# A change to a kernel

A Trainium2 kernel in raw Bass. Each change is traced through the code before it is run; then its result is given, and at the end why.

## The inputs

From the reference program:

~~~python
D_MODEL = 1024
BATCH = 1
SEQ = 512
DEPTH = 1
GRID_W = 64
N_MEM = 256
HEAD_DIM = 64
MIX_WIDTH = D_MODEL
POOL_WIDTH = MIX_WIDTH // 4
POOL_WINDOWS = (2, 4, 8, 16)
POOL_GROUP = POOL_WIDTH // len(POOL_WINDOWS)
MLSTM_WIDTH = MIX_WIDTH // 4
MLSTM_HEADS = MLSTM_WIDTH // HEAD_DIM
MLSTM_CHUNK = 128
MLSTM_CONV = 5
ATTN_Q_WIDTH = MIX_WIDTH // 2
ATTN_Q_HEADS = ATTN_Q_WIDTH // HEAD_DIM
ATTN_KV_HEADS = ATTN_Q_HEADS // 4
ATTN_KV_WIDTH = ATTN_KV_HEADS * HEAD_DIM
Q_BLOCK = 128
ROPE_THETA = 10000.0
IN_SPLITS = (POOL_WIDTH, MLSTM_WIDTH, MLSTM_WIDTH, MLSTM_WIDTH, MLSTM_WIDTH,
             2 * MLSTM_HEADS, 2 * MLSTM_HEADS, ATTN_Q_WIDTH, ATTN_KV_WIDTH, ATTN_KV_WIDTH)
IN_COLS = sum(IN_SPLITS)
CA_HEADS = 4
CA_WIDTH = D_MODEL // 2
CA_HEAD_DIM = CA_WIDTH // CA_HEADS
N_EXPERTS = 16
EC_CAPACITY_FACTOR = 2
D_FF_EXPERT = 2 * D_MODEL
EPS = 1e-6
F32 = jnp.float32
CTX_LEN = 256
MLA_HEADS = 8
MLA_NOPE = 64
MLA_ROPE = 32
MLA_V = 64
Q_LORA = 256
KV_LORA = 128
def setup_inputs(seed=0):
    out = dict(first_inputs(seed))
    for name, value in second_inputs(seed + 1).items():
        if name != "x":
            out[name + "_2"] = value
    return out
def setup_inputs(seed=0):
    import zlib
    import numpy as np
    out = dict(_drawn_inputs(seed))
    spreads = {}
    factors = {'mlstm_norm_g': 3.433,
     'q_norm_g': 8.0,
     'k_norm_g': 8.0,
     'norm_mem_g': 5.406,
     'ctx_2': 5.752,
     'b_mod_2': 8.0,
     'norm_g_2': 8.0,
     'g_cq_2': 8.0,
     'w_uq_2': 5.453,
     'g_ckv_2': 8.0,
     'rpb_2': 55.545}
    for name, (base, spread) in spreads.items():
        noise = np.random.default_rng([zlib.crc32(name.encode()), seed]).standard_normal(out[name].shape)
        drawn = base * np.exp(spread * noise) if base else spread * noise
        out[name] = jnp.asarray(drawn.astype(out[name].dtype))
    for name, factor in factors.items():
        out[name] = (out[name] * factor).astype(out[name].dtype)
    return out
~~~

## The kernel

This version passes the check below. Parts that the changes do not touch are left out, as marked.

~~~python
import math
from contextlib import ExitStack
import numpy as np
import concourse.bass as bass
from concourse import mybir
F32 = mybir.dt.float32
F32R = mybir.dt.float32r
ACT = mybir.ActivationFunctionType
ALU = mybir.AluOpType
AX = mybir.AxisListType.X
P = 128
D = 1024
KD = D // P
S = 512
# ... lines 15 to 28 left out
CA_H, CA_HD = 4, 128
# ... lines 30 to 36 left out
MLA_H, NOPE, ROPE = 8, 64, 32
QK_MLA = NOPE + ROPE
Q_LORA, KV_LORA = 256, 128
NA_H, NA_KR, NA_KC = 8, 8, 16
ROPE_THETA = 10000.0
BANK = 512
NBANK = 8
SLOT = 4096
# ... lines 45 to 83 left out
    def at(self, g):
        return self.psum[:, g % NBANK, :]
    def acquire(self, pe, g):
        if g >= NBANK:
            pe.wait_ge(self.free_sem[g % NBANK], g // NBANK)
    def filled(self, ins, g):
        ins.then_inc(self.full_sem[g % NBANK], 1)
    def full(self, eng, g):
        eng.wait_ge(self.full_sem[g % NBANK], g // NBANK + 1)
    def release(self, ins, g):
        ins.then_inc(self.free_sem[g % NBANK], 1)
    def drained(self, eng, g):
        eng.wait_ge(self.free_sem[g % NBANK], g // NBANK + 1)
def build(nc, a, out):
    ctx = ExitStack()
    pe, act, dve, pool, sp = nc.tensor, nc.scalar, nc.vector, nc.gpsimd, nc.sync
    with ctx:
        sems = {}
        def sem(name):
            if name not in sems:
                sems[name] = ctx.enter_context(nc.semaphore(name))
            return sems[name]
        def sb(name, cols, parts=P):
            return ctx.enter_context(nc.sbuf_tensor(name, [parts, cols], F32))
        psum = ctx.enter_context(nc.psum_tensor("psum", [P, NBANK, BANK], F32))
        B = Banks(nc, ctx, psum)
        ring_at = -(-nc.sbuf_base // 32) * 32
        ring = sb("ring", NSLOT * SLOT)
        x_flat = sb("x_res", T * D)
        hn_flat = sb("hn", T * D)
        W = sb("work_area", 10304)
        x_at = 4 * NSLOT * SLOT + ring_at
        hn_at, W_at = x_at + 4 * T * D, x_at + 8 * T * D
        def rounded(name, o, *dims, base=ring_at):
            return nc.alloc_sbuf_tensor_at(name, [P, *dims], F32R, offset=base + 4 * o)
        const = sb("const_sb", C_COS + NTOK)
        fill = sb("fill", 240)
        small = sb("small", SMALL)
# ... lines 122 to 129 left out
        def cut(base, o, *dims, parts=P):
            n = int(np.prod(dims))
            v = base[0:parts, o:o + n]
            if len(dims) == 2:
                v = v.rearrange("p (a b) -> p a b", a=dims[0])
            if len(dims) == 3:
                v = v.rearrange("p (a b c) -> p a b c", a=dims[0], b=dims[1])
            return v
        def slot(s):
            return ring[:, s * SLOT:(s + 1) * SLOT]
        ident = const[:, C_ID:C_ID + P]
# ... lines 141 to 154 left out
        stat = sm(64)
# ... lines 156 to 167 left out
        def link(ins):
            n_dve[0] += 1
            ins.then_inc(dve_step, 1)
            dve.wait_ge(dve_step, n_dve[0])
# ... lines 172 to 177 left out
        blk_lo = [rounded(f"block_lo{i}", i * SLOT, SLOT) for i in range(2)]
        w_hi = rounded("w_hi", 2 * SLOT, KD, BANK)
        w_in = [cut(slot(i), 0, KD, BANK) for i in (0, 1, 1, 0)]
# ... lines 181 to 183 left out
        ca_wkv = ring[:, 4 * SLOT:6 * SLOT].rearrange("p (k c) -> p k c", k=KD)
        mem = cut(slot(6), 0, 2, D)
        memT = cut(slot(6), 2048, KD, N_MEM)
        kT_ca = cut(W, 0, CA_H, N_MEM)
        v_ca = cut(W, 1024, 2, CA_H * CA_HD)
        hT, hT_lo = cut(slot(7), 0, KD, S), rounded("hT_lo", 7 * SLOT, KD, S)
        hT_hi = rounded("hT_hi", 3 * SLOT, KD, S)
        four = 4 * SLOT
# ... lines 192 to 224 left out
        gate_row = W[:, 9264:9264 + D]
        w_mod = [slot(i)[:, 0:3 * D] for i in (0, 1, 2, 3, 2, 3, 2, 3)]
        mod_sum = [W[:, 2048:2048 + 3 * D], W[:, 5120:5120 + 2 * D]]
        gate_lin = [W[0:1, 7168 + j * BANK:7168 + (j + 1) * BANK] for j in range(2)]
        sq_q = cut(ring, four, T, AT_H, HD)
        w_out = ring[:, 0:2 * SLOT].rearrange("p (k c) -> p k c", k=KD)
        ca_wq = cut(slot(2), 0, KD, CA_H * CA_HD)
        ca_wo = cut(slot(3), 0, CA_H, D)
        rope_t = [cut(W, 9264 + i * 256, AT_H, HD // 2) for i in range(2)]
        p_at = [slot(6)[:, 2048 + i * S:2048 + (i + 1) * S] for i in range(4)]
# ... lines 235 to 241 stand in the diff
        top8 = W[0:N_EXP, 4096:4096 + CAP]
        ctx_n = cut(W, 4160, 2, D)
        hcT = cut(W, 6656, KD, CTX)
        xsT = cut(W, 0, KD, P)
        silu_g = cut(W, 1024, 2, BANK)
        hid = cut(W, 2048, 2, BANK)
# ... lines 248 to 253 left out
        h2T, h2_lo = cut(slot(3), 0, KD, S), rounded("h2_lo", 3 * SLOT, KD, S)
        h2_hi = rounded("h2_hi", 4 * SLOT, KD, S)
        hc_lo = rounded("hc_lo", 5 * SLOT, KD, CTX)
        hc_hi = rounded("hc_hi", 5 * SLOT + 2048, KD, CTX)
        ckv_hi = rounded("ckv_hi", 2 * SLOT + 2048, KD, 160)
        cq_hi = rounded("cq_hi", 2 * SLOT, KD, Q_LORA)
        part_hi = rounded("part_hi", 2 * SLOT, 4, KD, P)
        square_junk, dve_junk = slot(6)[:, 0:D], slot(6)[:, D:2 * D]
        g_row = slot(6)[:, 2048:2048 + D]
        oaT = cut(slot(6), 0, 4, S)
        kT_mla = cut(ring, 6 * SLOT + 2048, MLA_H, NTOK, parts=QK_MLA)
        q_tok = cut(slot(2), 0, T, MLA_H, QK_MLA)
        ckv = cut(hn_flat, 0, KT2, KV_LORA + ROPE)
# ... lines 267 to 278 left out
        kbT = cut(ring, 6 * SLOT + 2048, 4, NTOK)
        vb = cut(ring, 6 * SLOT + 5120, KT2, NA_H * HD)
# ... lines 281 to 283 left out
        woa, woa_lo = cut(ring, 6 * SLOT + 2048, 4, D), rounded("woa_lo", 6 * SLOT + 2048, 4, D)
        wob, wob_lo = cut(slot(3), 0, 4, D), rounded("wob_lo", 3 * SLOT, 4, D)
        wab_hi = [rounded(f"wab_hi{i}", 6144 + i * 1024, 4, 2 * P, base=W_at) for i in range(2)]
        oa_hi, oa_lo = rounded("oa_hi", 0, 4, S, base=hn_at), rounded("oa_lo", 6 * SLOT, 4, S)
        ob_hi, ob_lo = rounded("ob_hi", 7 * SLOT + 2048, 4, S), rounded("ob_lo", 2048, 4, S, base=hn_at)
        yT, yT_lo = cut(W, 2048, KD, S), rounded("yT_lo", 2048, KD, S, base=W_at)
        sgb, yT_hi = cut(slot(5), 0, KD, S), rounded("yT_hi", 5 * SLOT, KD, S)
# ... lines 291 to 295 left out
        g_fin = W[:, D:2 * D]
        na_dram = nc.dram_tensor("na_scratch", [NA_H * (2 * NA_KR - 1), GRID_W, GRID_W], F32, kind="Internal").ap()
        def copy(eng, o, i, scale=None, bias=None):
            if eng is act:
# ... lines 300 to 304 left out
                return act.activation(o, i, ACT.Identity, **kw)
            if scale is None and bias is None:
                return dve.tensor_copy(o, i)
            if scale is None:
                return dve.tensor_scalar(o, i, bias, None, ALU.add)
# ... lines 310 to 315 stand in the diff
            squared, mean_ready, root_ready = sem("rows_squared"), sem("mean_ready"), sem("root_ready")
            norms[0] += 1
            norms[1] += tiles
            turn, rows = norms
            def on_act(junk=None):
# ... lines 321 to 324 left out
                act.activation(rt, ms, ACT.Sqrt).then_inc(root_ready, 1)
# ... lines 326 to 333 left out
        def add_norm(groups, src, dst, mark, arrived=None):
# ... lines 335 to 338 left out
            ss, ms, rt, rs = (stat[:, i * 8:i * 8 + T] for i in range(4))
            def on_act():
                for t in range(T):
# ... lines 342 to 347 left out
                    act.activation(rt[:, t:t + 1], ms[:, t:t + 1], ACT.Sqrt).then_inc(root_ready, 1)
            def on_dve():
                for t in range(T):
                    for n, g in enumerate(groups[2 * t:2 * t + 2]):
                        o = x_sb[:, t, n * BANK:(n + 1) * BANK]
# ... lines 353 to 355 left out
                    dve.tensor_scalar(ms[:, t:t + 1], ss[:, t:t + 1], 1.0 / D, EPS, ALU.mult, ALU.add).then_inc(mean_ready, 1)
# ... lines 357 to 360 left out
        def three_passes(g, o, w, x, weights_move=False):
            pairs = []
            for k in range(w[0].shape[1]):
                (wh, wl), (xh, xl) = ([half[:, k, :] for half in v] for v in (w, x))
                for a_, b_ in ((wh, xh), (wh, xl), (wl, xh)):
                    pairs.append((b_, a_) if weights_move else (a_, b_))
            B.filled(product(g, o, pairs), g)
        def turn_tiles(groups, src, mark, tiles=range(T)):
            for t, half in ((t, half) for t in tiles for half in range(2)):
# ... lines 370 to 372 left out
                for k in range(4):
                    ins = pe.transpose(B.at(g)[:, k * P:(k + 1) * P], src[:, t, (4 * half + k) * P:(4 * half + k + 1) * P], ident)
# ... lines 375 to 388 left out
        def transpose_rows(groups, src, tiles):
            per = BANK // (tiles * P)
            for i, g in enumerate(groups):
                B.acquire(pe, g)
                for k in range(i * per, (i + 1) * per):
                    for t in range(tiles):
                        o = ((k - i * per) * tiles + t) * P
                        ins = pe.transpose(B.at(g)[:, o:o + P], src[:, t, k * P:(k + 1) * P], ident)
                B.filled(ins, g)
        def drain_rows(eng, groups, tiles, dst, scale=None, bias=None):
            per = BANK // (tiles * P)
# ... lines 400 to 424 left out
        def attention(name, heads, segs, q_at, k_at, v_at, dv, pbuf, ptbuf, o_out, ready, bias=None, besides={}):
# ... lines 426 to 431 left out
            tmp_max = lambda i: stat[:, 32 + 2 * (i % 4):34 + 2 * (i % 4)]
            neg_max = lambda i: stat[:, 40 + i % 4:41 + i % 4]
            sums = lambda i: stat[:, 44 + 2 * (i % 4):46 + 2 * (i % 4)]
            recip = lambda i: stat[:, 52 + 2 * (i % 4):54 + 2 * (i % 4)]
            turned = lambda c, j: ptbuf[(c % sets) * len(heads[0]) + j]
            last_out = gid["O", len(heads) - 1][0]
            def on_pe():
                for s, n in ready:
                    pe.wait_ge(s, n)
                for kind, i in order:
# ... lines 442 to 447 left out
                    elif kind == "T":
                        pe.wait_ge(normed, i + 1)
                        for n, g in enumerate(gs):
                            B.acquire(pe, g)
                            for kt in range(4 * n, min(4 * n + 4, nkt)):
                                ins = pe.transpose(B.at(g)[:, (kt % 4) * P:(kt % 4 + 1) * P],
                                                   pbuf[i % np_][:, kt * P:(kt + 1) * P], ident)
# ... lines 455 to 466 left out
            def on_act():
                for kind, i in order:
# ... lines 469 to 485 left out
                    elif kind == "T":
# ... lines 487 to 489 left out
                        for n, g in enumerate(gs):
                            m = min(4, nkt - 4 * n)
                            B.full(act, g)
                            B.release(act.activation(turned(c, j)[:, 4 * n:4 * n + m, qt * P:(qt + 1) * P],
                                                     B.at(g)[:, 0:m * P].rearrange("p (k q) -> p k q", k=m),
                                                     ACT.Identity), g)
# ... lines 496 to 539 left out
        g_columns = B.take(1)
        hn_mix = sem("hn_mix")
        norm1_act, norm1_dve = add_norm([], x_sb, hn, hn_mix, arrived=[sem("x_in0"), sem("x_in1")])
# ... lines 543 to 546 left out
        def first_turns_pe():
            pe.wait_ge(sem("const_in"), 16)
# ... lines 549 to 586 left out
        in_parts = [(0, c * P, P, c * P, None) for c in range(4)]
# ... lines 588 to 590 left out
        in_rounded, in_split = sem("in_rounded"), sem("in_split")
        hT_split = sem("hT_split")
        def round_in_part(i):
            b, c, n, o, used = in_parts[i]
# ... lines 595 to 597 left out
            act.activation(w_hi[:, :, o:o + n], w_in[b][:, :, c:c + n], ACT.Identity).then_inc(in_rounded, 1)
        def rest_of_in_parts(lo, hi):
            for i in range(lo, hi):
                b, c, n, o, _ = in_parts[i]
                pool.wait_ge(in_rounded, i + 1)
                pool.tensor_tensor(w_in_lo[b][:, :, c:c + n], w_in[b][:, :, c:c + n],
                                   w_hi[:, :, o:o + n].bitcast(F32), ALU.subtract).then_inc(in_split, 1)
        def in_part(i):
            b, c, n, o, _ = in_parts[i]
            pe.wait_ge(in_split, i + 1)
# ... lines 608 to 619 left out
        def hT_split_act():
            for g in g_h1:
                B.drained(act, g)
            act.activation(hT_hi[:], hT, ACT.Identity).then_inc(sem("hT_rounded"), 1)
        def hT_split_dve():
            dve.wait_ge(sem("hT_rounded"), 1)
            B.full(dve, g_gate[0])
            dve.tensor_tensor(hT_lo[:], hT, hT_hi[:].bitcast(F32), ALU.subtract).then_inc(hT_split, 1)
# ... lines 628 to 641 left out
        def gate_act():
            g = g_gate[0]
            B.full(act, g)
            B.drained(act, g_columns[0])
            act.activation(gi, B.at(g)[0:8, :], ACT.Identity, bias=gate_bias[:, 0:1])
            B.release(copy(act, gf, B.at(g)[64:72, :], None, gate_bias[:, 1:2]), g)
        def project_act():
# ... lines 649 to 657 left out
            for t, g in enumerate(g_akv):
                B.full(act, g)
                act.activation(ak[:, t], B.at(g)[:, 0:128].rearrange("p (h d) -> p h d", h=2),
                               ACT.Identity).then_inc(sem("ak"), 1)
# ... lines 662 to 678 left out
        def pool_dve():
# ... lines 680 to 689 left out
            for c, lo, hi, s in ((0, 0, 64, p1[0:64, 0, w]), (0, 64, 128, p2[64:128, 0, w]),
                                 (1, 0, 64, p3[0:64, w]), (1, 64, 128, p1[64:128, 1, w])):
                link(dve.tensor_tensor(d_pool[lo:hi, c, :], s, inv_n[lo:hi, c, :], ALU.mult))
                dve.tensor_tensor(d_pool[lo:hi, c, :], d_pool[lo:hi, c, :], upad[lo:hi, c, w],
                                  ALU.subtract).then_inc(sem("pooled"), 1)
# ... lines 695 to 747 left out
        def gate_columns_act():
# ... lines 749 to 751 left out
            act.activation(gcols[:, 0:2], v[:, 0:2], ACT.Identity).then_inc(sem("gate_columns"), 1)
# ... lines 753 to 763 left out
        def silu_c_act():
            B.drained(act, g_columns[0])
# ... lines 766 to 884 left out
        def mlstm_act():
            act.wait_ge(sem("gate_columns"), 1)
            for h in range(ML_H):
                for d, g in enumerate(g_mm[h]):
# ... lines 889 to 894 left out
                    for i in range(T):
                        o = slice(i * P, S) if d == 0 else slice(0, (i + 1) * P)
# ... lines 897 to 901 left out
        def mlstm_values_act(h):
            for d, g in enumerate(g_mo[h]):
                B.full(act, g)
                v = B.at(g)[:, 0:T * V_MOVE].rearrange("p (t e) -> p t e", t=T)
                act.activation((hsum, htmp)[d][:, :, h, :], v[:, :, 0:HD], ACT.Identity).then_inc(sem("ml_values"), 1)
                B.release(act.activation(ml_den[:, 0, d, :, h], v[:, :, HD], ACT.Identity), g)
# ... lines 908 to 910 left out
        def mlstm_pool():
            for h in range(ML_H):
                for d in range(2):
# ... lines 914 to 916 left out
                    pool.affine_select(out=v, in_=v, pattern=[[0, T], [sign, P]], compare_op=ALU.is_ge, fill=0.0,
                                       base=0, channel_multiplier=-sign).then_inc(sem(f"ml_masked{d}"), 1)
        def mlstm_weights_dve(h):
            for d in range(2):
                dve.wait_ge(sem(f"ml_masked{d}"), h + 1)
                for i, g in enumerate(g_ms[h]):
                    o = slice(i * P, S) if d == 0 else slice(0, (i + 1) * P)
# ... lines 924 to 947 left out
        def mlstm_norm_pool():
# ... lines 949 to 959 left out
            rs = stat[:, 16:32].rearrange("p (t h) -> p t h", t=T).unsqueeze(3).to_broadcast([P, T, ML_H, HD])
            pool_link(pool.tensor_tensor(hsum, hsum, rs, ALU.mult))
            pool.tensor_tensor(flat, flat, sig_o, ALU.mult).then_inc(sem("y_mlstm"), 1)
        def mlstm_mean_dve():
            dve.wait_ge(sem("ml_squares"), 1)
            link(dve.tensor_reduce(stat[:, 0:16].rearrange("p (t h) -> p t h", t=T), htmp, AX, ALU.add))
            dve.tensor_scalar(stat[:, 16:32], stat[:, 0:16], 1.0 / HD, EPS, ALU.mult, ALU.add).then_inc(sem("head_means"), 1)
        def mlstm_root_act():
            act.wait_ge(sem("head_means"), 2)
            act.activation(stat[:, 0:16], stat[:, 16:32], ACT.Sqrt).then_inc(sem("head_roots"), 1)
        def mlstm_recip_dve():
            dve.wait_ge(sem("head_roots"), 2)
            dve.reciprocal(stat[:, 16:32], stat[:, 0:16]).then_inc(sem("ml_recip"), 1)
        def mlstm_out_pe():
            pe.wait_ge(sem("y_mlstm"), 1)
            transpose_rows(g_mlT, hsum.rearrange("p t h d -> p t (h d)"), T)
        def mlstm_out_drain(eng):
            drain_rows(eng, g_mlT, T, ymixT[:, 2:4, :])
        def rope_pairs(v, heads):
# ... lines 979 to 982 left out
            for t in range(T):
# ... lines 984 to 987 left out
                link(dve.tensor_tensor(even[:, t], even[:, t], t1, ALU.subtract))
# ... lines 989 to 994 left out
        def heads_dve():
# ... lines 996 to 998 left out
            for v, heads, gn, o, name in head_groups:
                sq = sq_q[:, :, 0:heads, :]
                link(dve.tensor_tensor(sq, v, v, ALU.mult))
                link(dve.tensor_reduce(stat[:, o:o + T * heads].rearrange("p (t h) -> p t h", t=T), sq, AX, ALU.add))
            means = stat[:, 0:N_HEAD_ROWS]
# ... lines 1004 to 1007 left out
            for v, heads, gn, o, name in head_groups:
                rs = stat[:, o:o + T * heads].rearrange("p (t h) -> p t h", t=T).unsqueeze(3).to_broadcast([P, T, heads, HD])
# ... lines 1010 to 1015 left out
        def heads_act():
            act.wait_ge(sem("head_means"), 1)
            means = stat[:, 0:N_HEAD_ROWS]
            act.activation(means, means, ACT.Sqrt).then_inc(sem("head_roots"), 1)
        def heads_pe():
            pe.wait_ge(sem("roped"), 1)
            for i, g in enumerate(g_qT):
                B.acquire(pe, g)
                for t in range(T):
                    ins = pe.transpose(B.at(g)[:, t * P:(t + 1) * P], aq[:, t, 2 * i:2 * i + 2, :].rearrange("p g d -> p (g d)"), ident)
# ... lines 1026 to 1029 left out
            for t in range(T):
                ins = pe.transpose(B.at(g)[:, t * P:(t + 1) * P], ak[:, t].rearrange("p h d -> p (h d)"), ident)
# ... lines 1032 to 1039 left out
        half = lambda h: slice((h // 4) * HD, (h // 4 + 1) * HD)
        attn_pe, attn_act, attn_dve, g_attn_end = attention(
# ... lines 1042 to 1046 left out
        g_mlT = B.take(2)
        g_out1 = B.take(2 * T)
        def add_product_pe(groups, lhs, rhs, chunks):
            for i, g in enumerate(groups):
                t, n = i // 2, i % 2
                B.acquire(pe, g)
                B.filled(product(g, B.at(g), [(lhs(k)[:, t * P:(t + 1) * P], rhs(k)[:, n * BANK:(n + 1) * BANK])
                                              for k in range(chunks)]), g)
        def out1_pe():
            pe.wait_ge(sem("w_out_in"), 16 * 3)
            for g in (*g_pool, *g_mlT, g_attn_end):
                B.drained(pe, g)
            add_product_pe(g_out1, lambda k: ymixT[:, k, :], lambda k: w_out[:, k, :], KD)
        hn_mem = sem("hn_mem")
        norm2_act, norm2_dve = add_norm(g_out1, x_sb, hn_ca, hn_mem)
        g_gate_row = B.take(2)
        g_mod = B.take(1)
        g_h2 = B.take(KD)
        g_modT = B.take(1)
        g_qca = B.take(CA_H)
        def qca_pe():
            pe.wait_ge(sem("ca_wq_in"), 16)
            for g in g_h2:
                B.drained(pe, g)
            for h, g in enumerate(g_qca):
                B.acquire(pe, g)
                B.filled(product(g, B.at(g), [(ca_wq[:, k, h * CA_HD:(h + 1) * CA_HD], hT[:, k, :]) for k in range(KD)]), g)
# ... lines 1074 to 1092 stand in the diff
        g_logitT = B.take(1)
        g_h3 += B.take(2)
        hn_ctx = sem("hn_ctx")
        normc_act, normc_dve = rms_rows(ctx_n, ctx_n, 2, D, hn_ctx)
        hT_junk = cut(W, 6656, 2, D)
# ... lines 1098 to 1102 left out
        def route_pe():
# ... lines 1104 to 1118 left out
            for t in range(T):
                ins = pe.transpose(B.at(g)[:, t * N_EXP:(t + 1) * N_EXP], logitsT[:, t * P:(t + 1) * P], ident[0:N_EXP, 0:N_EXP])
# ... lines 1121 to 1124 left out
            for t in range(T):
                ins = pe.transpose(B.at(g)[0:N_EXP, t * P:(t + 1) * P], aff[:, t, :], ident)
# ... lines 1127 to 1131 left out
            for t in range(T):
                ins = pe.transpose(B.at(g)[:, t * N_EXP:(t + 1) * N_EXP], slotT[:, t * P:(t + 1) * P], ident[0:N_EXP, 0:N_EXP])
# ... lines 1134 to 1149 left out
        def route_dve():
# ... lines 1151 to 1157 left out
            link(dve.tensor_reduce(stat[:, 32:36], v, AX, ALU.max))
            B.release(dve.tensor_tensor(aff, v, stat[:, 32:36].unsqueeze(2).to_broadcast([P, T, N_EXP]), ALU.subtract), g)
            dve.wait_ge(sem("exp_logits"), 1)
            link(dve.tensor_reduce(stat[:, 36:40], aff, AX, ALU.add))
            link(dve.reciprocal(stat[:, 40:44], stat[:, 36:40]))
            dve.tensor_tensor(aff, aff, stat[:, 40:44].unsqueeze(2).to_broadcast([P, T, N_EXP]), ALU.mult).then_inc(sem("aff"), 1)
# ... lines 1164 to 1176 left out
            B.release(dve.tensor_scalar(slot_of, B.at(g)[:, 0:T * N_EXP].rearrange("p (t e) -> p t e", t=T), 1.0, None,
                                        ALU.subtract), g)
# ... lines 1179 to 1192 left out
            q = i - KD
            return w_down[bass.ds(expert, 1), q * 512:(q + 1) * 512, :].rearrange("e (j p) d -> p (e j) d", p=P)
        def piece_target(s, i):
            return slot(s) if i < KD else slot(s).rearrange("p (j d) -> p j d", j=4)
# ... lines 1197 to 1203 stand in the diff
                    sp.dma_start(ctx_n, a["ctx_2"][0].rearrange("(t p) d -> p t d", p=P)).then_inc(sem("ctx_in"), 16)
                for i in slots:
                    load_piece(0, i, i)
            with sp.Fori(0, PAIRS - 1) as p:
                for n in range(AHEAD, PIECES + AHEAD):
# ... lines 1209 to 1222 left out
        def experts_pe():
            for g in before_experts:
                B.drained(pe, g)
            with pe.Fori(0, PAIRS) as p:
# ... lines 1227 to 1234 left out
                for t in range(T):
                    ins = pe.transpose(psum[:, 7, t * P:(t + 1) * P], selg[:, t, :], ident)
# ... lines 1237 to 1239 left out
                for e in range(2):
                    for k in range(KD):
                        w = piece(12 * e + k, p)
                        for c in range(4):
                            for h in range(2):
                                ins = pe.matmul(psum[h * 64:(h + 1) * 64, c, :], xsT[:, k, e * CAP:(e + 1) * CAP],
                                                w[:, (2 * c + h) * BANK:(2 * c + h + 1) * BANK],
                                                start=(k == 0), stop=(k == KD - 1), skip_group_check=True)
                        ins.then_inc(slot_free[(12 * e + k) % NSLOT], 1)
                    for b in range(2):
                        pe.wait_ge(hid_ready, 4 * p + 2 * e + b + 1)
                        for j in range(4):
                            ins = pe.transpose(psum[:, TURN[b], j * P:(j + 1) * P], hid[:, b, j * P:(j + 1) * P], ident)
                        ins.then_inc(hidT_full, 1)
                    for q in range(4):
# ... lines 1255 to 1260 left out
                        for j in range(4):
                            for n in range(2):
                                ins = pe.matmul(psum[n * 64:(n + 1) * 64, 6, :], hidT[b][:, j, h, :],
                                                w[:, j, n * BANK:(n + 1) * BANK], start=(q == 0 and j == 0),
# ... lines 1265 to 1268 left out
                for i, bank in enumerate(ADD_BANKS):
                    t, n = i // 2, i % 2
                    pe.matmul(psum[:, bank, :], selgT[:, t * P:(t + 1) * P], ypair[:, n * BANK:(n + 1) * BANK],
# ... lines 1272 to 1279 left out
        def experts_act():
            with act.Fori(0, PAIRS) as p:
                act.wait_ge(xsT_full, 2 * p + 1)
                v = psum[:, GATHER[0], :].rearrange("p (k c) -> p k c", k=4)
                for k in range(4):
                    ins = act.activation(xsT[:, k, :], v[:, k, :], ACT.Identity, scale=gain["norm_ffn_g"][:, k:k + 1])
                ins.then_inc(xsT_sb[0], 1)
                for e in range(2):
# ... lines 1288 to 1291 left out
                    act.activation(hidT[0].rearrange("p j h c -> p (j h c)"), psum[:, TURN[0], :],
                                   ACT.Identity).then_inc(hidT_sb[0], 1)
                    y_done(act, p, e)
                    for n in range(2):
                        act.activation(ypair[e * 64:(e + 1) * 64, n * BANK:(n + 1) * BANK], psum[n * 64:(n + 1) * 64, 6, :],
                                       ACT.Identity).then_inc(y_sb, 1)
        def experts_dve():
            link(dve.memset(stat[:, 0:1], 0.0))
            dve.memset(stat[:, 1:2], 0.0).then_inc(added, 1)
            iota = const[:, C_IOTA:C_IOTA + CAP]
            with dve.Fori(0, PAIRS) as p:
# ... lines 1303 to 1305 left out
                for t in range(T):
                    for e in range(2):
                        o = slice(e * CAP, (e + 1) * CAP)
# ... lines 1309 to 1325 left out
                for i, bank in enumerate(ADD_BANKS):
                    t, n = i // 2, i % 2
                    o = x_sb[:, t, n * BANK:(n + 1) * BANK]
# ... lines 1329 to 1331 left out
        blocks = [(w2, C2["ckv"], 160), (w2, C2["cq"], Q_LORA), (w2, C2["za"], BANK)]
        blocks += [(w2, C2[n], BANK) for n in ("kb", "qb", "zb", "vb")]
        blocks += [(w2, C2[n] + j * BANK, BANK) for j in range(2) for n in ("ga", "gb")]
        BLOCK = dict(ckv=0, cq=1, za=2, kb=3, qb=4, zb=5, vb=6, g=7)
# ... lines 1336 to 1344 left out
        parts = [(BLOCK["ckv"], 0, 160, ckv_hi), (BLOCK["cq"], 0, Q_LORA, cq_hi)]
# ... lines 1346 to 1348 left out
        PART = dict(ckv=0, cq=1, za=2, kb=6, qb=10, zb=14, vb=18, g=22)
        w_rounded, w_split = sem("w_rounded"), sem("w_split")
        def round_part(i, used=None):
            b, c, n, high = parts[i]
            act.wait_ge(block_loaded[b % 2], 16 * (b // 2 + 1))
            if used is not None:
                B.full(act, used)
            act.activation(high[:], block_view(b)[:, :, c:c + n], ACT.Identity).then_inc(w_rounded, 1)
        def rest_of_parts(lo, hi):
            for i in range(lo, hi):
                b, c, n, high = parts[i]
                pool.wait_ge(w_rounded, i + 1)
                pool.tensor_tensor(block_lo(b)[:, :, c:c + n], block_view(b)[:, :, c:c + n],
                                   high[:].bitcast(F32), ALU.subtract).then_inc(w_split, 1)
# ... lines 1363 to 1369 left out
                src, c0, n = blocks[b]
                if b >= 2:
                    B.full(sp, last_of_block[b - 2])
                sp.dma_start(block_view(b), src[:, c0:c0 + n].rearrange("(k p) c -> p k c", p=P)).then_inc(block_loaded[b % 2], 16)
        hn_x2 = sem("hn_x2")
# ... lines 1375 to 1380 stand in the diff
                else:
                    act.wait_ge(sem("xg"), t + 1)
# ... lines 1383 to 1392 stand in the diff
                pool.wait_ge(added, 2 * T * (PAIRS - 1) + 2 * t + 3)
                pool.tensor_tensor(hn[:, t, :], x_sb[:, t, :], g_row, ALU.mult).then_inc(sem("xg"), 1)
        def two_norms_dve():
            dve.wait_ge(sem("g_row_in"), 16)
            dve.wait_ge(added, 2 * T * PAIRS + 1)
# ... lines 1398 to 1402 left out
            link(dve.tensor_scalar(means2[:, 0:T], sums2[:, 0:T], 1.0 / D, EPS, ALU.mult, ALU.add))
            link(dve.reciprocal(recips2[:, 0:T], means2[:, 0:T]))
            link(dve.tensor_tensor(means2[:, T:], sums2[:, T:], recips2[:, 0:T], ALU.mult))
            dve.tensor_scalar(means2[:, T:], means2[:, T:], 1.0 / D, EPS, ALU.mult, ALU.add).then_inc(sem("x_means"), 1)
# ... lines 1407 to 1418 left out
        def ctx_split(eng):
            if eng is act:
                act.activation(hc_hi[:], hcT, ACT.Identity).then_inc(sem("hc_rounded"), 1)
            else:
                eng.wait_ge(sem("hc_rounded"), 1)
                eng.tensor_tensor(hc_lo[:], hcT, hc_hi[:].bitcast(F32), ALU.subtract).then_inc(sem("hc_split"), 1)
        def x2_split(eng):
            tile = lambda v, t: v[:, :, t * P:(t + 1) * P]
            for t in range(T + 1):
                if t < T:
                    drain_tiles(eng, g_x2[2 * t:2 * t + 2], tile(h2T, t), mod[:, KD:, 0], mod[:, 0:KD, 0])
                    if eng is act:
                        for g in g_x2[2 * t:2 * t + 2]:
                            B.drained(act, g)
                        act.activation(tile(h2_hi, t), tile(h2T, t), ACT.Identity).then_inc(h2_rounded, 1)
                        if t == 1:
                            round_part(PART["cq"])
                if eng is dve and t >= 1:
                    dve.wait_ge(h2_rounded, t)
                    dve.tensor_tensor(tile(h2_lo, t - 1), tile(h2T, t - 1), tile(h2_hi, t - 1).bitcast(F32),
                                      ALU.subtract).then_inc(h2_split, 1)
# ... lines 1440 to 1446 left out
        last_of_block.update({BLOCK["ckv"]: g_ckv[-1], BLOCK["cq"]: g_cq[-1], BLOCK["za"]: g_za[-1]})
        def mla_in_pe():
            for i, (name, groups, n) in enumerate((("ckv", g_ckv, 160), ("cq", g_cq, Q_LORA))):
                w = part(PART[name])
                for t, g in enumerate(groups):
                    pe.wait_ge(*((h2_split, t + 1) if t < T else (sem("hc_split"), 1)))
                    B.acquire(pe, g)
                    three_passes(g, B.at(g)[:, 0:n], w, tokens(t), weights_move=True)
            channels_pe("za", g_za)
        def channels_pe(name, groups):
            for c, g in enumerate(groups):
                w = part(PART[name] + c)
                B.acquire(pe, g)
                three_passes(g, B.at(g), w, h2)
        norm_kv_act, norm_kv_dve = rms_rows(ckv[:, :, 0:KV_LORA], ckv[:, :, 0:KV_LORA], KT2, KV_LORA, sem("ckv_n"))
        norm_q_act, norm_q_dve = rms_rows(cq, cq, T, Q_LORA, sem("cq_n"))
        def mla_in_act():
            for t, g in enumerate(g_ckv):
                B.full(act, g)
                B.release(copy(act, ckv[:, t, :], B.at(g)[:, 0:160]), g)
            for c in range(2):
                round_part(PART["za"] + c, g_ckv[-1])
# ... lines 1469 to 1474 left out
            for c in range(2, 4):
                round_part(PART["za"] + c, g_cq[-1])
# ... lines 1477 to 1482 left out
        def rotate_halves(v, cos, sin, done=None):
# ... lines 1484 to 1490 left out
            link(dve.tensor_tensor(x1, x1, t1, ALU.subtract))
            return dve.tensor_tensor(x2, x2, t0, ALU.add)
        cos2, sin2 = (const[:, c:c + 64].rearrange("p (t a f) -> p t a f", t=T, a=2) for c in (C_COS2, C_SIN2))
        def mla_in_dve():
            norm_kv_dve()
            kr = ckv[:, 0:T, KV_LORA:].rearrange("p t (a x f) -> p t a x f", a=2, x=2)
# ... lines 1497 to 1506 left out
        def mla_up_pe():
            pe.wait_ge(sem("ckv_n"), KT2)
            pe.wait_ge(sem("kr"), 1)
            for groups, c0, n in ((g_ckvT, 0, KV_LORA), (g_krT, KV_LORA, ROPE)):
                for i, g in enumerate(groups):
                    B.acquire(pe, g)
                    for t in range(T * i, min(T * i + T, KT2)):
                        ins = pe.transpose(B.at(g)[0:n, (t % T) * P:(t % T + 1) * P], ckv[:, t, c0:c0 + n], ident)
                    B.filled(ins, g)
            pe.wait_ge(sem("cq_n"), T)
            for c, g in enumerate(g_cqT):
                B.acquire(pe, g)
                for t in range(T):
                    ins = pe.transpose(B.at(g)[:, t * P:(t + 1) * P], cq[:, t, c * P:(c + 1) * P], ident)
# ... lines 1521 to 1538 left out
            for h, g in enumerate(g_qT2):
                B.acquire(pe, g)
                for t in range(T):
                    ins = pe.transpose(B.at(g)[0:QK_MLA, t * P:(t + 1) * P], q_tok[:, t, h, :], ident)
# ... lines 1543 to 1654 left out
        def wab_part(i, w, w_lo, landed, groups, name):
# ... lines 1656 to 1658 left out
            used = groups[2 * i - 3] if i >= 2 else (g_ya[2 * i + 5] if name == "b" else g_na_end)
# ... lines 1660 to 1676 left out
        def round_out_part(i):
            whole, high, low, landed, used = out_parts[i]
# ... lines 1679 to 1682 left out
            act.activation(high, whole, ACT.Identity).then_inc(out_rounded, 1)
        def rest_of_out_parts(lo, hi):
            for i in range(lo, hi):
                whole, high, low, landed, used = out_parts[i]
                pool.wait_ge(out_rounded, i + 1)
                pool.tensor_tensor(low, whole, high.bitcast(F32), ALU.subtract).then_inc(out_split, 1)
# ... lines 1689 to 1712 left out
        def round_y(j):
            act.wait_ge(sem("yT"), j + 1)
            act.activation(yT_hi[:, j, :], yT[:, j, :], ACT.Identity).then_inc(sem("yT_rounded"), 1)
# ... lines 1716 to 1739 left out
        def y_dve():
# ... lines 1741 to 1754 left out
            for i, g in enumerate(g_out3):
                t, n = i // 2, i % 2
                c = slice(n * BANK, (n + 1) * BANK)
# ... lines 1758 to 1765 left out
        def rest_of_y(j):
            dve.wait_ge(sem("yT_rounded"), j + 1)
            dve.tensor_tensor(yT_lo[:, j, :], yT[:, j, :], yT_hi[:, j, :].bitcast(F32), ALU.subtract).then_inc(sem("yT_split"), 1)
        last_stat = stat[:, 0:2 * T].rearrange("p (t i) -> p t i", i=2)
        last_turn = list(norms)
        squared, mean_ready, root_ready = sem("rows_squared"), sem("mean_ready"), sem("root_ready")
        def last_norm_act():
            for t in range(T):
# ... lines 1774 to 1776 left out
                act.activation(last_stat[:, t, 0:1], last_stat[:, t, 1:2], ACT.Sqrt).then_inc(root_ready, 1)
        def last_norm_dve(t):
# ... lines 1779 to 1781 left out
            dve.tensor_scalar(last_stat[:, t, 1:2], last_stat[:, t, 0:1], 1.0 / D, EPS, ALU.mult, ALU.add).then_inc(mean_ready, 1)
# ... lines 1783 to 1790 left out
        def first_loads():
            sp.dma_start(const[:, 0:C_END], a["shape_const"]).then_inc(sem("const_in"), 16)
            sp.dma_start(mem, a["mem"][0].rearrange("(t p) d -> p t d", p=P)).then_inc(sem("mem_in"), 16)
            for i in range(2):
                t = slice(2 * i, 2 * i + 2)
# ... lines 1796 to 1827 left out
            for j in range(2):
                sp.dma_start(gate_lin[j], a["b_mod_2"][:, 2 * D + j * BANK:2 * D + (j + 1) * BANK]).then_inc(sem("gate_lin_in"), 16)
# ... lines 1830 to 1841 left out
            sp.dma_start(ca_wo, a["ca_wo"][0].rearrange("(k p) c -> p k c", p=P)).then_inc(sem("ca_wo_in"), 16)
# ... lines 1843 to 1864 left out
        def second_loads():
# ... lines 1866 to 1869 left out
            sp.dma_start(g_row, row_of(a["final_norm_g"], D)).then_inc(sem("g_row_in"), 16)
# ... lines 1871 to 1884 left out
            sp.dma_start(g_fin, row_of(a["final_g_2"], D)).then_inc(sem("g_fin_in"), 16)
# ... lines 1886 to 1902 left out
        def _(_):
# ... lines 1904 to 1913 left out
            for v in range(2):
                ins = pool.memset(pick[:, v, v:v + 1], 1.0)
            ins.then_inc(sem("pads"), 1)
            rest_of_in_parts(4, len(in_parts))
            mlstm_pool()
# ... lines 1919 to 1924 stand in the diff
            ctx_split(pool)
            rest_of_parts(1, PART["g"] + 8)
            rest_of_out_parts(0, 1)
            rest_of_parts(PART["g"] + 8, PART["g"] + 12)
            rest_of_out_parts(1, 2)
            rest_of_parts(PART["g"] + 12, len(parts))
            rest_of_out_parts(2, len(out_parts))
        @block.tensor
        def _(_):
# ... lines 1934 to 1948 left out
            turn_tiles(g_h2, hn_ca, hn_mem)
# ... lines 1950 to 1958 left out
            mla_pe()
            na_in_pe()
            na_ready_pe()
            na_pe()
            y_pe()
# ... lines 1964 to 1971 stand in the diff
                round_in_part(i)
            gate_act()
            memory_drain(act)
            gates_act()
            project_act()
# ... lines 1977 to 1979 left out
            heads_act()
            project_vo_act()
            pool_act()
            mlstm_act()
# ... lines 1984 to 1989 stand in the diff
            qca_drain(act)
            ca_act()
            norm3_act()
            drain_tiles(act, g_h3, hT, gain["norm_ffn_g"])
# ... lines 1994 to 2008 left out
        def _(_):
            drain_rows(dve, g_memT, 2, memT)
            norm1_dve()
            B.drained(dve, g_columns[0])
# ... lines 2013 to 2026 left out
            drain_tiles(dve, g_h2, hT, gain["norm_mem_g"])
# ... lines 2028 to 2045 left out
_INPUTS = ["x", "mem", "norm_mix_g", "w_in", "pool_w", "pool_scale", "mlstm_conv_w", "mlstm_gate_b", "mlstm_norm_g",
           "q_norm_g", "k_norm_g", "w_out", "norm_mem_g", "ca_wq", "ca_wkv", "ca_wo", "norm_ffn_g", "router_w",
           "expert_w_gu", "expert_w_down", "final_norm_g", "c_2", "ctx_2", "c_ctx_2", "w_mod_2", "b_mod_2", "norm_g_2",
           "w_in_2", "g_cq_2", "w_uq_2", "g_ckv_2", "w_ukv_2", "rpb_2", "w_oa_2", "w_ob_2", "w_out_2", "final_g_2"]
def kernel(**inputs):
# ... lines 2051 to 2056 left out
    out = nc.dram_tensor("out", (1, S, D), F32, kind="ExternalOutput").ap()
    build(nc, aps, out)
    return run_bass_kernel_spmd(nc, [arrays], core_ids=[0]).results[0]["out"]
~~~

## The check

Each version is built for the chip and then run in the instruction-level simulator with its race detector on. The run must end, and the outputs must be finite and agree with the reference within bounds. A version can fail by a data race, a semaphore race, a deadlock, NaN or inf, wrong values, a read of memory that it has not written, or a refusal by the build. The simulator fills memory that was never written with NaN and refuses most reads of bytes that still belong to an earlier tile.

## Change 1, to the kernel above

~~~diff
--- before.py
+++ after.py
@@ -235,7 +235,8 @@
         pt_at = [cut(slot(7), i * 2048, T, S) for i in range(2)]
         hn_ca = cut(ring, four, T, D)
         qT_ca = cut(W, 2048, CA_H, S)
-        oT_ca = cut(W, 4096, CA_H, S)
+        ca_wo_lo, ca_wo_hi = rounded("ca_wo_lo", 3 * SLOT, CA_H, D), rounded("ca_wo_hi", 6 * SLOT, CA_H, D)
+        oT_hi, oT_lo = rounded("oT_hi", 4096, CA_H, S, base=W_at), rounded("oT_lo", 5 * SLOT, CA_H, S)
         p_ca = [W[:, 6144 + i * N_MEM:6144 + (i + 1) * N_MEM] for i in range(4)]
         pt_ca = [cut(W, 7168, 2, S), cut(W, 8192, 2, S)]
         affT, left, slotT, ones16 = (W[0:N_EXP, 2048 + i * S:2048 + (i + 1) * S] for i in range(4))
@@ -310,6 +311,9 @@
             if bias is None:
                 return dve.tensor_scalar(o, i, scale, None, ALU.mult)
             return dve.tensor_scalar(o, i, scale, bias, ALU.mult, ALU.add)
+        def load_sqrt_act():
+            act.wait_ge(sem("const_in"), 16)
+            act.activation(stat[:, 62:63], ident[:, 0:1], ACT.Sqrt)
         norms = [0, 0]
         def rms_rows(src, dst, tiles, width, mark):
             ss, ms, rt, rs = (stat[:, i * 8:i * 8 + tiles] for i in range(4))
@@ -1074,19 +1078,34 @@
         def qca_drain(eng):
             for h, g in enumerate(g_qca):
                 drain(eng, g, qT_ca[:, h, :], B.at(g), CA_HD ** -0.5)
+        def split_o(i, o):
+            link(dve.tensor_copy(oT_hi[:, i, :], o))
+            return dve.tensor_tensor(oT_lo[:, i, :], o, oT_hi[:, i, :].bitcast(F32), ALU.subtract)
+        def ca_wo_act():
+            act.wait_ge(sem("ca_wo_in"), 16)
+            B.full(act, g_attn_end)
+            B.full(act, g_mlT[-1])
+            act.activation(ca_wo_hi[:], ca_wo, ACT.Identity).then_inc(in_rounded, 1)
+        def ca_wo_pool():
+            pool.wait_ge(in_rounded, len(in_parts) + 1)
+            pool.tensor_tensor(ca_wo_lo[:], ca_wo, ca_wo_hi[:].bitcast(F32), ALU.subtract).then_inc(in_split, 1)
         ca_pe, ca_act, ca_dve, g_ca_end = attention(
             "ca", [(h,) for h in range(CA_H)], [N_MEM],
             lambda h, qt: qT_ca[:, h, qt * P:(qt + 1) * P], lambda h, si: kT_ca[:, h, :],
             lambda h, kt: v_ca[:, kt, h * CA_HD:(h + 1) * CA_HD], CA_HD, p_ca, pt_ca,
-            lambda i, o: dve.tensor_copy(oT_ca[:, i, :], o), [])
+            lambda i, o: split_o(i, o), [])
         g_out2 = B.take(2 * T)
         def ca_all_pe():
             for g in g_qca:
                 B.drained(pe, g)
             ca_pe()
-            pe.wait_ge(sem("ca_wo_in"), 16)
+            pe.wait_ge(in_split, len(in_parts) + 1)
             B.drained(pe, g_ca_end)
-            add_product_pe(g_out2, lambda k: oT_ca[:, k, :], lambda k: ca_wo[:, k, :], CA_H)
+            for i, g in enumerate(g_out2):
+                t, c = slice(i // 2 * P, (i // 2 + 1) * P), slice(i % 2 * BANK, (i % 2 + 1) * BANK)
+                B.acquire(pe, g)
+                three_passes(g, B.at(g), [v[:, :, c] for v in (ca_wo_hi, ca_wo_lo)], [v[:, :, t] for v in (oT_hi, oT_lo)],
+                             weights_move=True)
         hn_ffn = sem("hn_ffn")
         norm3_act, norm3_dve = add_norm(g_out2, x_sb, hn, hn_ffn)
         g_h3 = [*B.take(KD - 2)]
@@ -1197,7 +1216,7 @@
         def load_piece(expert, i, s):
             sp.dma_start(piece_target(s, i), piece_source(expert, i)).then_inc(slot_loaded[s], 16)
         def experts_sp():
-            for used, slots in ((g_out1[-1], (0, 1, 6)), (g_h2[-1], (4,)), (g_qca[-1], (5, 2)), (g_out2[-1], (3,)),
+            for used, slots in ((g_out1[-1], (0, 1)), (g_h2[-1], (4,)), (g_qca[-1], (2,)), (g_out2[-1], (3, 5, 6)),
                                 (g_logit[0], (7,))):
                 B.full(sp, used)
                 if 3 in slots:
@@ -1375,6 +1394,7 @@
         g_x2 = B.take(2 * T)
         sums2, means2, roots2, recips2 = (stat[:, 32 + 8 * i:40 + 8 * i] for i in range(4))
         def two_norms_act():
+            load_sqrt_act()
             for n, (i, t) in enumerate(((0, 0), (0, 1), (0, 2), (1, 0), (1, 1), (0, 3), (1, 2))):
                 if i == 0:
                     act.wait_ge(added, 2 * T * (PAIRS - 1) + 2 * t + 3)
@@ -1383,10 +1403,9 @@
                 act.activation(square_junk, (x_sb, hn)[i][:, t, :], ACT.Square,
                                accum_out=sums2[:, i * T + t:i * T + t + 1]).then_inc(sem("x_squared"), 1)
                 act.wait_ge(sem("x_squared"), n + 1)
-            round_part(PART["ckv"])
-            act.activation(square_junk[:, 0:1], square_junk[:, 0:1], ACT.Sqrt)
             act.wait_ge(sem("x_means"), 1)
             act.activation(roots2, means2, ACT.Sqrt).then_inc(sem("x_roots"), 1)
+            round_part(PART["ckv"])
         def two_norms_pool():
             pool.wait_ge(sem("g_row_in"), 16)
             for t in range(T - 1):
@@ -1919,6 +1938,7 @@
             mod_pool(0, 2)
             mlstm_norm_pool()
             mod_pool(2, 3)
+            ca_wo_pool()
             na_table_build()
             two_norms_pool()
             rest_of_parts(0, 1)
@@ -1964,8 +1984,10 @@
         @block.scalar
         def _(_):
             drain_rows(act, g_memT, 2, memT)
+            load_sqrt_act()
+            norm1_act()
             columns_act()
-            norm1_act()
+            B.drained(act, g_columns[0])
             drain_tiles(act, g_h1, hT, gain["norm_mix_g"])
             hT_split_act()
             for i in range(4):
@@ -1984,6 +2006,7 @@
             heads_drain(act)
             attn_act()
             mlstm_out_drain(act)
+            ca_wo_act()
             norm2_act()
             mod_act()
             drain_tiles(act, g_h2, hT, gain["norm_mem_g"])
~~~

### Trace

1. The diff, hunk by hunk:
   - Views: `oT_ca` (W 4096..6143) is replaced by `oT_hi` at the same place. `oT_lo` is in slot 5 (2048 floats), `ca_wo_hi` fills slot 6 (4096 floats), and `ca_wo_lo` lies over `ca_wo` in slot 3.
   - `load_sqrt_act`: waits `const_in`, reads `ident[:, 0:1]`, writes `stat[:, 62:63]`.
   - `split_o`, `ca_wo_act`, `ca_wo_pool`: one further count each on `in_rounded` and `in_split`. Output projection 2 becomes `three_passes`.
   - `experts_sp`: slots 5 and 6 now wait for `g_out2[-1]`.
   - `two_norms_act`: table load moved to the front, `round_part(PART["ckv"])` moved behind the root.
   - Pool calls `ca_wo_pool()` before `na_table_build()`. ACT runs norm1 before `columns_act`, adds `B.drained(act, g_columns[0])`, and calls `ca_wo_act()` before `norm2_act()`.

2. Sizes. `ca_wo_hi` is 4*1024 = 4096 floats, exactly slot 6. `oT_lo` is 4*512 = 2048, the first half of slot 5. `oT_hi` ends at W 6144, where `p_ca` begins; `qT_ca` ends at 4096. No new space is taken and no live neighbour in cross attention is touched.

3. Does `split_o` use legal operands? `o` replaces the source of a PSUM drain. The copy reads it and writes SBUF. The subtraction reads `o` and `oT_hi` in SBUF. The Trainium skill's PSUM page lets a VectorE instruction take at most one tensor from PSUM, which holds. The same-engine read of `oT_hi` is a read after write that the VectorE page calls unsafe without a semaphore; `link(dve.tensor_copy(...))` waits on `dve_step`, which closes it. The returned subtraction is the last reader of the bank, so a release put on it comes after both reads.

4. Shapes in the projection. For i = 0: t = 0..127, c = 0..511. i = 3: t = 128..255, c = 512..1023. i = 7: t = 384..511, c = 512..1023. `w[0].shape[1]` is 4, so each bank gets 12 products. With `weights_move=True` the pair is (oT part [128,128], ca_wo part [128,512]), giving tokens by columns in one bank of 512. The old code used the same lhs and rhs. The products are hi*hi, lo*hi and hi*lo; only lo*lo is dropped. `three_passes` itself calls `B.filled`, and `B.acquire` stands before it. Both operands are F32R views written under those names by DVE, ACT and Pool.

5. Counts. `round_in_part` gives one `in_rounded` per part and `rest_of_in_parts` one `in_split` per part. Pool calls `rest_of_in_parts(4, len(in_parts))` long before `ca_wo_pool`, so its new increment is number len+1 in the printed order. `pool.wait_ge(in_rounded, len(in_parts) + 1)` can only be met with the ACT conversion included, if all input parts were rounded earlier; the Pool splits of all parts need exactly that. Each semaphore has one incrementing engine in the printed lines. PE waits for len+1 on `in_split`. No mixing is seen.

6. Is slot 3 overwritten too early? ACT reads `ca_wo` after `ca_wo_in`; Pool writes `ca_wo_lo` in place after `in_rounded`. Same index read and written, the scheme `hT_lo` uses over `hT`. PE reads after `in_split`. SP reloads slot 3 after `B.full(sp, g_out2[-1])`, which follows the last of the eight groups. Closed.

7. Slot 6 before `ca_wo_hi`. Visible tenants: `mem`, `memT`, and `p_at` at 2048..4095. `B.full(act, g_attn_end)` follows the last O product, which follows every transpose of `p_at`. `B.full(act, g_mlT[-1])` covers the mLSTM transposes. Could something else live there until `g_out1[-1]`, the old release point? Only out1's own operands would qualify: `w_out` is in slots 0 and 1, while `ymixT` is placed in a left-out line. Slot 6's upper half held `p_at` while attention rows were being collected, so a full 4096-float `ymixT` does not fit there. No visible conflict. After it, the SP load waits for `g_out2[-1]`.

8. Slot 5 before `oT_lo`. The old load needed only `g_qca[-1]` full. DVE's first write follows a CA output group; `ca_pe()` is issued after `B.drained(pe, g)` for all `g_qca`. So the new writer is later than the old one. The reload after `g_out2[-1]` follows all reads. Without the moved slots in `experts_sp` this would race; the tuple `(3, 5, 6)` closes it. `if 3 in slots` still fires once, and `ctx_n` at W 4160 still lands after `oT_hi` was read.

9. Does the early `act.wait_ge(sem("ca_wo_in"), 16)` close a cycle? ACT now blocks before `norm2_act` and `mod_act`. Slot 3 also serves `w_mod` blocks 3, 5 and 7, so SP's load of `ca_wo` follows their consumption. If that needed `mod_act`, or SP waited on anything after norm2, there would be a cycle. The printed consumer side is `mod_pool(0, 2)` and `mod_pool(2, 3)`, both ahead of `ca_wo_pool` on Pool; the bodies and the SP waits before `ca_wo` are left out. Nothing printed ties them to norm2. The two PE waits, `g_attn_end` and `g_mlT`, both stand before `g_out1`. Pool's new wait stands after all its mod work, and `na_table_build` serves the later block. No cycle is shown, but this place stays the least certain.

10. ACT's start. `norm1_act` now comes before `columns_act`. DVE runs `norm1_dve()` before `B.drained(dve, g_columns[0])`, so norm1 needs no columns on either engine. PE may wait for the column bank, but norm1 waits on DMA and DVE, not PE. The gain columns are now written just before `drain_tiles(act, g_h1, ...)` reads them; `B.drained(act, g_columns[0])` puts a completion wait between. Its junk target is in left-out lines, so an overlap with `mem` cannot be tested.

11. `stat[:, 62]`. Attention's highest use is `recip`, 52..59; norms use 0..31; routing shows 32..43; head rows are 40 columns. `recips2` is 56..63 and does contain 62. Does the warm-up clobber it? The second call is the first ACT instruction of `two_norms_act`; DVE's visible first reciprocal writes 56..59. Any use of 60..63 needs roots, hence `x_roots`, incremented by a later ACT instruction, and the skill's PSUM page makes ScalarE's queue strict FIFO. `roots2` is 48..55, untouched. The source is the identity, 0 or 1, loaded after `const_in`, so no NaN.

12. Moving `round_part(PART["ckv"])`. It increments `w_rounded` first, still before `cq`. Pool's `two_norms_pool` precedes `rest_of_parts(0, 1)`, so Pool's `xg` work does not need it. DVE's visible path to `x_means` uses squares only. Its writes go to slot 2 as before, only later. The removed Sqrt on `square_junk` carried no increment.

13. Weighing. Operands, shapes, counts and reload points agree. The riskiest access is the write of `ca_wo_hi` into slot 6 ahead of out1, closed for its visible tenants by `B.full(act, g_attn_end)` and `B.full(act, g_mlT[-1])`. What remains is the unseen SP wait before `ca_wo`. The forecast is that the version passes.

Verdict before the run: it passes the check (chance of passing: 80 in 100).

### Result

The version passed the check.

## Why change 1 passed

A near version failed with a data race:

~~~text
RaceCondition: Single-core race (core 0)
READ(small) without proper synchronization with prior op WRITE(small) which is Activation instruction #14, but this READ is only synchronized with Activation instructions through #12.
Prior Instruction I-6220 : ACT Activation wait:S[bank_full4]>=1 out=[dt.float32@small_set:[[672, 128], [1, 89]]] in=[dt.float32@psum_set+2048:[[4096, 128], [1, 89]], 0, 1, 0] func=ActivationFunctionType.Identity 
[cut]
~~~

From that version to this one:

~~~diff
--- before.py
+++ after.py
@@ -1988,4 +1988,5 @@
             norm1_act()
             columns_act()
+            B.drained(act, g_columns[0])
             drain_tiles(act, g_h1, hT, gain["norm_mix_g"])
             hT_split_act()
~~~

The weak place is the new ACT order. `columns_act()` writes the gain columns, and `drain_tiles(act, g_h1, hT, gain["norm_mix_g"])` reads them on the same engine. Before the change `norm1_act()` stood between the two; its waits likely covered the write, though its body is partly left out. The change moves it ahead of `columns_act()`, and `B.drained(act, g_columns[0])` takes over. It waits on `free_sem` of the column bank; by the result, that covers the write.

The near version differs only by that line. Its message names a write of 89 columns of `small` from PSUM after `S[bank_full4]>=1`, Activation instruction #14, while the read is synchronized only through #12. The write is likely the column copy in `columns_act()`, and the reader, which is cut from the message, likely the first activation of `drain_tiles`.

The rule comes from the message together with the repair, which adds a wait on ACT alone: a read needs synchronization with the prior write even on one engine. The Trainium skill's VectorE page agrees in kind: it reports a ScalarE accumulator output read stale as the next op's `scale` without a semaphore. The near version on a chip: not run.

Elsewhere, `(3, 5, 6)` holds the reloads of slots 5 and 6 until `g_out2[-1]` is full, and `link(dve.tensor_copy(oT_hi[:, i, :], o))` orders the split.

The trace in hindsight. The forecast was right. Step 10 found the decisive line: the columns are "written just before" the drain reads them, and `B.drained(act, g_columns[0])` stands between. Step 13 ranked the slot 6 write as riskiest instead; the near run shows the column wait to be needed and does not test the slot 6 waits. 

Among the steps resting on left-out lines or a guess: 3 (what `o` is), 7 ("Only out1's own operands would qualify"), 9 (the SP waits before `ca_wo`), 10 (norm1 needs no columns, and its junk target), 11 (who writes `stat` 60..63).

The pass settles, for the simulator, the doubts about a cycle through `ca_wo_in`, the tenants of slot 6 and the junk target.

To carry over. When a block whose waits stood between a write and a later read on the same engine is moved away, check that a completion wait for that write still stands before the read.
